# A change to a kernel

A Trainium2 kernel in Tile. Each change is traced through the code before it is run; then its result is given, and at the end why.

## The inputs

From the reference program:

~~~python
D_MODEL = 1024
BATCH = 1
SEQ = 512
DEPTH = 1
DEC_BATCH = 8
DEC_SEQ = 4
PAST_LEN = 2048
PAGE_SIZE = 128
RW_HEAD = 64
RW_HEADS = (D_MODEL // 2) // RW_HEAD
RW_WIDTH = RW_HEADS * RW_HEAD
W_LORA = 64
A_LORA = 64
G_LORA = 128
RW_GN_EPS = 64e-5
RW_SHIFT = 3 * RW_WIDTH + W_LORA + A_LORA + G_LORA
NSA_HEAD = 64
NSA_HEADS = (D_MODEL // 2) // NSA_HEAD
NSA_KV = 2
NSA_HPG = NSA_HEADS // NSA_KV
NSA_WIDTH = NSA_HEADS * NSA_HEAD
NSA_KV_COLS = NSA_KV * NSA_HEAD
NSA_SCALE = NSA_HEAD ** -0.5
CMP_STRIDE = 16
CMP_LEN = 2 * CMP_STRIDE
CMP_HID = 128
SEL_BLOCK = 64
SEL_TOPK = 16
WINDOW = 512
Q_BLOCK = 128
D_FF = 2816
N_IN = RW_SHIFT + NSA_WIDTH + 6 * NSA_KV_COLS + 3 * NSA_HEADS + 2 * D_MODEL
ALPHA = (2 * DEPTH) ** 0.25
BETA = (8 * DEPTH) ** -0.25
LN_EPS = 1e-5
NEG_INF = -1e30
BIG = 1e9
kernel_name = 'hybrid_rwkv7_nsa_macaron_deepnorm_step'
~~~

The reference program's inputs, by name, type and shape:

~~~text
x_prompt: float32 [1, 512, 1024]
x_sample: float32 [8, 4, 1024]
c_prompt: float32 [1, 1024]
c_sample: float32 [8, 1024]
cache_kv_cmp: float32 [1, 160, 128, 2, 2, 64]
cache_kv_sel: float32 [1, 160, 128, 2, 2, 64]
state_kv_win: float32 [1, 8, 512, 2, 2, 64]
state_wkv: float32 [1, 8, 8, 64, 64]
state_shift: float32 [1, 8, 1792]
page_table: int32 [8, 16]
w_ada: float32 [1, 1024, 9216]
b_ada: float32 [1, 9216]
ln_g: float32 [1, 3, 1024]
ln_b: float32 [1, 3, 1024]
ffn_w_gate: float32 [1, 2, 1024, 2816]
ffn_w_up: float32 [1, 2, 1024, 2816]
ffn_w_down: float32 [1, 2, 2816, 1024]
w_in: float32 [1, 1024, 5144]
b_in: float32 [1, 5144]
rw_mu: float32 [1, 1792]
rw_w0: float32 [1, 512]
rw_w2: float32 [1, 64, 512]
rw_a0: float32 [1, 512]
rw_a2: float32 [1, 64, 512]
rw_g2: float32 [1, 128, 512]
rw_k_k: float32 [1, 512]
rw_k_a: float32 [1, 512]
rw_r_k: float32 [1, 8, 64]
rw_ln_w: float32 [1, 512]
rw_ln_b: float32 [1, 512]
nsa_phi_pe: float32 [1, 2, 32, 64]
nsa_phi_w1: float32 [1, 2, 32, 64, 128]
nsa_phi_w2: float32 [1, 2, 128, 64]
w_out_a: float32 [1, 512, 1024]
w_out_b: float32 [1, 512, 1024]
w_o: float32 [1, 1024, 1024]
~~~

## The kernel

This version passes the check below. Parts that the changes do not touch are left out, as marked.

~~~python
import math
from contextlib import ExitStack
import numpy as np
import concourse.bass as bass
import concourse.tile as tile
from concourse import mybir
F32 = mybir.dt.float32
F32R = mybir.dt.float32r
I32 = mybir.dt.int32
AF = mybir.ActivationFunctionType
ALU = mybir.AluOpType
AX = mybir.AxisListType
PSUM = bass.MemoryType.PSUM
D = 1024
KT = D // 128
NP = 512
NB = 8
NT = 4
NS = NB * NT
TOK = NP + NS
# ... lines 21 to 45 left out
FF_PARTS = [(0, 8), (8, 15), (15, 22)]
def _constants():
    p = np.arange(128)
    c = {}
    c["ident"] = np.eye(128)
    c["ones_d"] = np.full((128, 128), 1.0 / D)
    same64 = (p[:, None] // 64) == (p[None, :] // 64)
    c["blk"] = same64 * 1.0
    c["blkm"] = same64 / 64.0
    incl = same64 & (p[:, None] <= p[None, :])
    strict = same64 & (p[:, None] < p[None, :])
    c["tri"] = np.concatenate([incl, strict], 1) * 1.0
    s = p % 64
    t = np.arange(64)
    c["mA"] = (s[:, None] < t[None, :]) * 1.0
    c["mE"] = (s[:, None] <= t[None, :]) * 1.0
    c["m16"] = ((s[:, None] // 16 == t[None, :] // 16) & (s[:, None] < t[None, :])) * 1.0
    sel = np.zeros((128, 15, 128))
    for k in range(15):
        sel[16 * (p // 16) + k, k, p] = 1.0
    c["sel16"] = sel.reshape(128, -1)
    t16 = np.arange(16)
    c["i16"] = (p[:, None] % 16 == t16[None, :]) * 1.0
    c["mX32"] = ((p[:, None] % 32) // 16 == np.arange(2)[None, :]) * 1.0
    t32 = np.arange(32)
    c["mW"] = ((p[:, None] % 32 >= 16) & (t32[None, :] < 16)) * 1.0
    c["i64"] = (s[:, None] == t[None, :]) * 1.0
    c["diag"] = np.where(p[None, :] <= p[:, None], 0.0, NEG)
    n = np.arange(32)
    ok = np.stack([(16 * n[None, :] + 31 <= 128 * qt + p[:, None]) & (n[None, :] < 31) for qt in range(4)], 1)
    c["cmask"] = np.where(ok, 0.0, NEG).reshape(128, -1)
    c["cvalid"] = (ok * 1.0).reshape(128, -1)
    q32 = p % 32
    sb = (q32[:, None] // 4 == t32[None, :] // 4)
    c["tri4"] = np.concatenate([sb & (q32[:, None] <= t32[None, :]), sb & (q32[:, None] < t32[None, :])], 1) * 1.0
# ... lines 81 to 87 stand in the diff
    rt = (p % 16) // 4
    new = []
    for r in range(2):
        m = (t32[None, :] // 4 == 4 * r + b4[:, None]) & (t32[None, :] % 4 <= rt[:, None])
        new.append(np.where(m, 0.0, NEG))
    c["newmask"] = np.concatenate(new, 1)
    c["winmask"] = np.where(np.arange(4)[None, :] > rt[:, None], 0.0, NEG)
    c["gsum"] = (p[:, None] // 4 == p[None, :] // 4) * 1.0
    rr = []
    for r in range(2):
        rr.append((q32[:, None] // 4 == 4 * r + b4[None, :]) & (q32[:, None] % 4 == rt[None, :]))
    c["grow"] = np.concatenate(rr, 1) * 1.0
    hd = (p % 32) // 16 * 4 + p % 4
    c["gparts"] = (q32[:, None] == np.arange(24)[None, :]) * 1.0
    c["hmask"] = np.repeat(hd[:, None] == np.arange(8)[None, :], 3, 1) * 1.0
    groups = {"g": ["ident"], "s": ["ones_d"],
              "a": ["diag", "cmask", "cvalid", "gparts"],
              "q": ["newmask", "winmask", "gsum", "grow", "hmask"],
              "r": ["tri", "blk", "tri4"],
              "t": ["mA", "mE", "m16", "sel16", "i16", "mX32", "mW", "i64", "mG4", "i32", "bmask", "blkm"]}
    offs, span, cols, o = {}, {}, [], 0
    for gname, names in groups.items():
        o0 = o
        for k in names:
            v = np.asarray(c[k], np.float32).reshape(128, -1)
            offs[k] = (gname, o - o0, o - o0 + v.shape[1])
            cols.append(v)
            o += v.shape[1]
        span[gname] = (o0, o)
    return np.ascontiguousarray(np.concatenate(cols, 1)), offs, span
CONSTS, COFF, CSPAN = _constants()
def build(tc, I, O, upto=99, dbg=None):
    nc = tc.nc
    V, S, T, G, SY = nc.vector, nc.scalar, nc.tensor, nc.gpsimd, nc.sync
    es = ExitStack()
# ... lines 123 to 142 left out
    def sm(shape=(128, 512), tag="sm"):
        return smp.tile([128, 512], F32, tag=tag, name=nm("sm"))
    def mm():
        return mmp.tile([128, 2, 512], F32, tag="mm", name=nm("mm"))
    def evict(out, in_):
        cnt["ev"] += 1
        if cnt["ev"] % 2:
            S.copy(out, in_)
        else:
            V.tensor_copy(out, in_)
    def mul(out, a, b):
        V.tensor_tensor(out, a, b, ALU.mult)
    def add(out, a, b):
        V.tensor_tensor(out, a, b, ALU.add)
    def sub(out, a, b):
        V.tensor_tensor(out, a, b, ALU.subtract)
    def stt(out, a, s, b, o0, o1):
        V.scalar_tensor_tensor(out, a, s, b, o0, o1)
    def ts(out, a, s1, s2, o0=ALU.mult, o1=ALU.add):
        V.tensor_scalar(out, a, s1, s2, o0, o1)
    def act(out, in_, f, bias=None, scale=1.0, accum_out=None):
# ... lines 164 to 168 left out
        S.activation(out, in_, f, scale=scale, **kw)
    def dump(name, ap):
        if dbg is not None and name in dbg:
# ... lines 172 to 181 left out
    def C(k):
        g_, a, b = COFF[k]
        return cgrp[g_][:, a:b]
# ... lines 185 to 208 left out
    def load_raw(src, eng=None):
        raw = wp.tile([128, wn], F32, tag="raw", name=nm("raw"), bufs=4)
        a, b = src.shape[1], src.shape[2]
        v = raw[:, :a * b].rearrange("p (a b) -> p a b", a=a)
        (eng or SY).dma_start(v, src)
        return v
    def split(raw, hl=None):
# ... lines 216 to 219 left out
        hi, lo = hl
        hv = hi[:, :a * b].rearrange("p (a b) -> p a b", a=a)
        lv = lo[:, :a * b].rearrange("p (a b) -> p a b", a=a)
        S.copy(hv, raw)
        sub(lv, raw, hv.bitcast(F32))
        return hv, lv
    def load_w(src, hl=None):
        return split(load_raw(src), hl)
    def wview(w, r0, r1, c0, c1):
        return w[r0:r1, c0:c1].rearrange("(k p) n -> p k n", p=128)
    def dense(ps, w, xs, nk, m=128, cut=272):
        hv, lv = w
        cols = [(0, 0, cut), (1, cut, TOK - cut)]
        for k in range(nk):
            xh, xl = xs(k)
            for j, (ww, xx) in enumerate(((hv, xh), (hv, xl), (lv, xh))):
# ... lines 236 to 238 left out
    def dense_half(pss, ws, xs, nk, c0, n):
        for k in range(nk):
            xh, xl = xs(k)
            for ps, (hv, lv) in zip(pss, ws):
                for j, (ww, xx) in enumerate(((hv, xh), (hv, xl), (lv, xh))):
# ... lines 244 to 259 left out
    def gather(b):
        raws[b] = []
        for c in range(4):
            graw = p0.tile([128, 1024], F32, tag="graw", name=nm("graw"), bufs=G_BUFS)
            ins = G.indirect_dma_start(out=graw, out_offset=None, in_=ctab,
# ... lines 265 to 272 left out
    for a in range(4):
        (SY if a % 2 else S).dma_start(pt[32 * a:32 * a + 32],
# ... lines 275 to 278 left out
    for a in range(4):
        G.iota(p31i[32 * a:32 * a + 32], [[0, 1]], base=a, channel_multiplier=4)
    V.tensor_scalar(p31i, p31i, 31, None, ALU.bitwise_and)
    V.tensor_scalar(idx, pt, 32, None, ALU.mult)
# ... lines 283 to 286 left out
    ident = C("ident")
    def c_prep(b, c):
# ... lines 289 to 293 left out
        ins = S.copy(xh[:, c], tr)
        cuts[b] = ins.ins
        (G if c in (C_POOL if b else C_POOL0) else V).tensor_tensor(xl[:, c], tr, xh[:, c].bitcast(F32), ALU.subtract)
# ... lines 297 to 305 left out
    G.memset(peT[:, 32:], 0.0)
    SY.dma_start(peT[:, 0:32], I["phi_pet"])
    pbs = sm()
    for v in range(2):
        for o in range(2):
            if v == 0:
                raw = load_raw(w1t[v, o])
            else:
                with tc.issue_after(halved):
                    raw = load_raw(w1t[v, o], S)
            cut = S.copy(w1h[:, v, o], raw).ins
            halved = cut if v == 0 else halved
            W1_ENG(V, G).tensor_tensor(w1l[:, v, o], raw, w1h[:, v, o].bitcast(F32), ALU.subtract)
            for jj in range(8):
                c, q = 16 * v + 8 * o + jj, 32 * (jj % 4)
                T.matmul(pbs[q:q + 32, 128 * v:128 * v + 128], peT[:, c:c + 32], raw[:, jj, :],
                         start=(o == 0 and jj < 4), stop=(o == 1 and jj > 3), tile_position=(0, q))
# ... lines 323 to 325 left out
    for v in range(2):
        T.matmul(pbs[:, 4 * v:4 * v + 4], pbr[:, 128 * v:128 * v + 128],
                 ident.rearrange("p (a b) -> p a b", a=4)[:, :, 0], start=True, stop=True)
    V.tensor_reduce(pebias, pbs[:, 0:8].rearrange("p (v a) -> p v a", v=2), AX.X, ALU.add)
    gather(1)
    def c_mm(b, v, jj):
# ... lines 332 to 336 left out
        for o in range(2):
            for j, (ww, xx) in enumerate(((w1h, xh), (w1l, xh), (w1h, xl))):
# ... lines 339 to 351 left out
    def c_out(b, ge, tile_=c_tile):
        ps = sm()
# ... lines 354 to 359 left out
        S.dma_start(kcd[:, :, b, :], kv.rearrange("p (v n) -> p v n", v=2))
# ... lines 361 to 377 left out
    V.tensor_copy(onesr, C("ones_d"))
# ... lines 379 to 383 left out
    def rows(dst, r, src, n):
        SY.dma_start(dst[r:r + n, :], src.rearrange("(r p) -> r p", p=128))
# ... lines 386 to 401 left out
    for h in range(2):
# ... lines 403 to 405 left out
        for j in range(7):
            T.transpose(tps[:, j * NB:(j + 1) * NB], sh_raw[:, j * 128:(j + 1) * 128], ident[:NB, :NB])
# ... lines 408 to 412 left out
    for k in range(KT):
        T.transpose(tps[:, k * 9:k * 9 + 9], sil[:, k * 128:(k + 1) * 128], ident[:9, :9])
# ... lines 415 to 417 left out
    T.transpose(tps[:, 0:120], rv0[0:120, :], ident[:120, :120])
    T.transpose(tps[:, 128:206], rv1[0:78, :], ident[:78, :78])
    V.tensor_copy(pv[:, 0:120], tps[:, 0:120])
    V.tensor_copy(pv[:, 128:206], tps[:, 128:206])
    ts(hpv[:, 0:4], pcol(A0, 4), 0.5, None, ALU.mult, ALU.bypass)
    ts(hpv[:, 4:8], pcol(KA_, 4), 0.5, None, ALU.mult, ALU.bypass)
    ts(hpv[:, 8:12], pcol(KA_, 4), -0.5, 1.0)
    ts(hmg, pcol(BMG, 16), 0.5, None, ALU.mult, ALU.bypass)
    ts(qb8, pcol(BQ, 4), 0.125, None, ALU.mult, ALU.bypass)
    w_ada = I["w_ada"][0]
    def ada(mods, pool_, tag):
        nq = 2 * len(mods)
        hold = {}
        def step(k):
# ... lines 432 to 434 left out
            for i, m in enumerate(mods):
                for h in range(2):
                    q = 2 * i + h
                    T.matmul(hold["ps"][32 * q:32 * q + 32, :], silT[:, k, :], raws_[i][:, h * 512:(h + 1) * 512],
                             start=(k == 0), stop=(k == KT - 1), tile_position=(0, 32 * q))
# ... lines 440 to 450 left out
        def finish():
            np_ = 32 * nq
            row = pool_.tile([128, D], F32, tag=tag, name=nm(tag), bufs=4)[:, 0:512]
            S.copy(row[:np_], hold["ps"][:np_])
            ps2 = sm()
            p2v = ps2.rearrange("p (c q n) -> p c q n", c=4, q=4)
            for c in range(4):
                T.transpose(p2v[:, c, 0:nq, :].rearrange("p q n -> p (q n)"), row[:np_, c * 128:(c + 1) * 128],
                            ident[:np_, :np_])
            for i, m in enumerate(mods):
                for h in range(2):
                    add(modT[:, m, 4 * h:4 * h + 4, :], p2v[:, :, 2 * i + h, 0:9],
                        pv[:, B_ADA + m * 8 + 4 * h:B_ADA + m * 8 + 4 * h + 4].unsqueeze(2).to_broadcast([128, 4, 9]))
# ... lines 464 to 466 left out
                if m in (2, 5, 8):
                    ts(mv, mv, 1.0, 0.5 / ALPHA, ALU.add, ALU.mult)
        return [lambda k=k: both(k) for k in range(KT + 1)] + [finish]
    def x_in(qt):
        m = 128 if qt < 4 else NS
        xr = wp.tile([128, D], F32, tag="raw", name=nm("raw"), bufs=4)
        src = I["x_prompt"][0, qt * 128:(qt + 1) * 128, :] if qt < 4 else I["x_sample"].rearrange("b t d -> (b t) d")
        SY.dma_start(xr[:m], src)
        for hf in range(2):
            tps = sm()
            for c in range(4):
                k = 4 * hf + c
                T.transpose(tps[:, c * 128:c * 128 + m], xr[:m, k * 128:(k + 1) * 128], ident[:m, :m])
# ... lines 480 to 482 left out
    def sel_rows():
        G.iota(p64i, [[0, 1]], base=0, channel_multiplier=1)
        with tc.issue_after(cuts[2]):
            for h in range(2):
                S.dma_start(pt8[64 * h:64 * h + 64].rearrange("p (c b) -> p c b", c=8),
                            bass.AP(ptab.tensor, NB * h, [[0, 64], [2 * NB, 8], [1, NB]]))
        with tc.issue_after(preps[5, 0]):
            V.tensor_scalar(p64i, p64i, 63, None, ALU.bitwise_and)
            V.tensor_scalar(idx8, pt8, 64, None, ALU.mult)
# ... lines 492 to 507 left out
    def mod_sample(out, x, sc, sh, k):
        V.tensor_tensor(bt(out), bt(x), modT[:, sc, k, 1:9].unsqueeze(2).to_broadcast([128, NB, NT]), ALU.mult)
        V.tensor_tensor(bt(out), bt(out), modT[:, sh, k, 1:9].unsqueeze(2).to_broadcast([128, NB, NT]), ALU.add)
    HT, NL = TOK // 2, TOK - 256
    def ln_prep(wk, k, h, run):
# ... lines 513 to 528 left out
        if k == KT - 2:
            res = []
            for tag, a in zip("zq", run):
                hi, lo = t_(tag + "h", F32R), t_(tag + "l", F32R)
                S.copy(hi, a)
                sub(lo, a, hi.bitcast(F32))
                res.append((hi, lo))
            return res
        return None
    def ln_sums(st, k, parts):
        for ps, xs_ in zip(st, parts or ()):
            for j, xx in enumerate(xs_):
                T.matmul(ps[:, 0:HT], onesr if len(xs_) == 2 else onesr.bitcast(F32), xx,
                         start=(k == KT - 2 and j == 0), stop=(k == KT - 1))
    def ln_scale(wk, st):
# ... lines 544 to 546 left out
        sub(rstd, q, rstd)
        act(rstd, rstd, AF.Sqrt, bias=eps_ln)
        V.reciprocal(rstd, rstd)
        mul(mr, m, rstd)
        return rstd, mr
    def layer_norm(wk, i, u, nsc, nsh):
        gs = wk.tile([128, KT, 2], F32, tag="gs", name=nm("gs"))
        mul(gs[:, :, 0], pcol(LNG + 8 * i, 8), modT[:, nsc, :, 0])
        mul(gs[:, :, 1], pcol(LNB + 8 * i, 8), modT[:, nsc, :, 0])
        add(gs[:, :, 1], gs[:, :, 1], modT[:, nsh, :, 0])
        def step(h, sc, k):
            rstd, mr = sc
            cs, m = slice(HT * h, HT * h + HT), HT - NS * h
            n = xT[:, k, cs]
            mul(n, n, rstd)
            if k < 2:
                sub(n, n, mr)
            else:
                G.tensor_tensor(n, n, mr, ALU.subtract)
# ... lines 566 to 570 left out
            S.copy(u[0][:, k, cs], uf)
            sub(u[1][:, k, cs], uf, u[0][:, k, cs].bitcast(F32))
# ... lines 573 to 576 left out
    class LayerNormOut:
        def __init__(self, wk, i):
            self.wk, self.t, self.i = wk, {}, i
            self.gb = [wk.tile([128, D], F32, name=f"lno{j}") for j in range(2)]
            for t, name in zip(self.gb, ("ln_g", "ln_b")):
                src = I[name][0, i]
                SY.dma_start(t, bass.AP(src.tensor, src.offset, [[0, 128], [1, D]]))
            fx = [yap.tile([128, 4 * TOK], dt, tag=f"yah{j}", name=f"lnx{j}") for j, dt in enumerate((F32R, F32))]
            self.rows, self.lhs = fx[0][:, 0:D], fx[0][:, D:D + NL]
# ... lines 586 to 635 left out
        def close(self):
# ... lines 637 to 641 left out
            for j, tag in enumerate("zq"):
                hi, lo = [lnp.tile([128, NL], F32R, tag=tag + c_, name=nm("lh")) for c_ in "hl"]
# ... lines 644 to 648 left out
            A, B, sg, lhs = slice(0, 64), slice(64, 128), self.sg, self.lhs
# ... lines 650 to 703 left out
    def last_product(load, xs, nk, gm, wk, between, final=None):
        ws, sc = [], []
# ... lines 706 to 732 left out
    def ffn(i, u, gm, wk, todo, early, mid, down_slots, between, lnw=None, final=None):
# ... lines 734 to 744 left out
        for f0, f1 in FF_PARTS:
# ... lines 746 to 758 left out
            for f in range(f0 + len(hs), f1):
                pg, pu = mm(), mm()
                ws = [load_w(src) for src in gate_up(i, f)]
# ... lines 762 to 834 left out
        ps = mm()
        dense(ps, w, usrc(u), KT, m=n, cut=256)
# ... lines 837 to 839 left out
        ps = proj(MG0 + s_ * D + n * 128)
        g_ = p_()
        hb = hmg[:, 8 * s_ + n:8 * s_ + n + 1]
        act(v256(g_), pr(ps), AF.Tanh, bias=hb, scale=0.5)
# ... lines 844 to 892 left out
        ps = proj(KV0 + j * 128)
# ... lines 894 to 897 left out
        act(v256(t), pr(ps), AF.Identity, bias=pcol(BKV + j))
# ... lines 899 to 929 left out
    def prompt_compress(v):
        x2 = ap_.tile([128, 1024], F32, tag="pp", name=nm("x2"), bufs=3)[:, 0:512]
        x2 = x2.rearrange("p (g n j) -> p g n j", g=2, n=32)
        for g in range(2):
            src = kvt[0, v][64 * g:64 * g + 64, 0:NP].rearrange("p (n j e) -> p n j e", n=32, e=2)
            for e in range(2):
                evict(x2[64 * e:64 * e + 64, g], src[:, :, :, e])
        ps = sm()
# ... lines 938 to 948 left out
        ps = sm()
# ... lines 950 to 968 left out
        ps = mm()
# ... lines 970 to 977 left out
        act(v256(gT), pr(ps), AF.Identity, bias=gb_)
# ... lines 979 to 993 left out
        ps = sm()
# ... lines 995 to 1001 left out
        st = ap_.tile([128, 2, 8], F32, tag="stc", name=nm("stc"), bufs=2)
# ... lines 1003 to 1020 left out
        ps = mm()
# ... lines 1022 to 1025 left out
        st = ap_.tile([128, 4], F32, tag="st", name=nm("st"), bufs=4)
# ... lines 1027 to 1035 left out
    def prompt_transposes(i, br, qt):
# ... lines 1037 to 1039 left out
        for g in range(2):
# ... lines 1041 to 1044 left out
            src = tps.rearrange("p (k q) -> p k q", k=4)[:, 0:qt + 1]
# ... lines 1046 to 1065 left out
        ps = proj(j * 128)
# ... lines 1067 to 1113 left out
    def samp_cmp(r):
        h = {}
        ps = sm()
        for b4 in range(4):
            T.matmul(ps[rows_of(b4), 0:128], qrows(4 * r + b4), kcv[r][0][:, b4, :], start=True, stop=True,
                     tile_position=(0, 32 * b4))
        st = sp.tile([128, 2], F32, tag="sts", name=nm("sts"), bufs=2)
# ... lines 1121 to 1129 left out
    def samp_cmp2(r, h):
        pc = h["pc"]
        ps = sm()
# ... lines 1133 to 1144 left out
        ts(h["smk"], sc[:, 0:NSEL], -1.0, NEG, ALU.not_equal, ALU.mult)
        tps = sm()
        T.transpose(tps[:, 0:128], pc[:, 1:129], ident)
# ... lines 1148 to 1157 left out
    def chunk_keys(raws_):
        kks = []
        for pr_ in range(2):
            tps = sm()
            for q in range(4):
                T.transpose(tps[:, q * 128:(q + 1) * 128], raws_[2 * pr_ + q // 2][:, q % 2, 0:128], ident)
# ... lines 1164 to 1167 left out
    def chunk_scores(r, br, c, h, kks):
# ... lines 1169 to 1171 left out
        if c is None:
            ps = sm()
            for b4 in range(4):
                T.matmul(ps[rows_of(b4), 0:32], qrows(4 * r + b4), ksn[:, br - 1, :], start=True, stop=True,
                         tile_position=(0, 32 * b4))
            add(e, ps[:, 0:32], C("newmask")[:, r * 32:(r + 1) * 32])
        else:
            ps = sm()
            for b4 in range(4):
                T.matmul(ps[rows_of(b4), 0:256], qrows(4 * r + b4), kks[b4 // 2][:, (b4 % 2) * 256:(b4 % 2) * 256 + 256],
                         start=True, stop=True, tile_position=(0, 32 * b4))
            if br == 1:
                V.tensor_tensor(e.rearrange("p (j k q) -> p j k q", j=2, q=32),
                                ps[:, 0:256].rearrange("p (j k q) -> p j k q", j=2, q=32),
                                h["smk"][:, 4 * c:4 * c + 4].unsqueeze(1).unsqueeze(3).to_broadcast([128, 2, 4, 32]),
                                ALU.add)
            else:
                S.copy(e, ps[:, 0:256])
                if c == 0:
                    ev = e.rearrange("p (j q) -> p j q", j=2)[:, :, 0:2]
                    add(ev, ev, C("winmask").rearrange("p (q j) -> p j q", j=2))
        st = sp.tile([128, 4], F32, tag="sto", name=nm("sto"), bufs=6)
# ... lines 1194 to 1198 left out
        if s_["m"] is not None:
            stt(s_["l"], s_["l"], st[:, 2:3], st[:, 1:2], ALU.mult, ALU.add)
# ... lines 1201 to 1203 left out
    def chunk_weights(c, e):
        tps = sm()
        pT = sp.tile([128, 256], F32, tag="spT", name=nm("spT"), bufs=2)
        if c is None:
            T.transpose(tps[:32, 0:128], e, ident)
            evict(pT[:32, 0:128], tps[:32, 0:128])
        else:
            for j in range(2):
                T.transpose(tps[:, j * 128:(j + 1) * 128], e[:, j * 128:(j + 1) * 128], ident)
            evict(pT, tps[:, 0:256])
        return pT
    def chunk_values(r, br, c, h, raws_, st, first_, pT):
# ... lines 1216 to 1226 left out
        else:
            stt(s_["acc"], s_["acc"], st[:, 2:3], acc[:, 0:128], ALU.mult, ALU.add)
    def samp_out(r, h):
        ps = sm()
        T.matmul(ps[:, 0:24], C("grow")[0:32, r * 128:(r + 1) * 128], gts, start=True, stop=True)
        gm = sp.tile([128, 24], F32, tag="gm", name=nm("gm"))
        mul(gm, ps[:, 0:24], C("hmask"))
# ... lines 1234 to 1236 left out
        ts(yr, yr, gr_[:, 0:1], None, ALU.mult, ALU.bypass)
        for br in (1, 2):
            s_ = h[br]
            V.reciprocal(s_["l"], s_["l"])
            mul(gr_[:, br:br + 1], gr_[:, br:br + 1], s_["l"])
            stt(yr, s_["acc"], gr_[:, br:br + 1], yr, ALU.mult, ALU.add)
        tps = sm()
        T.transpose(tps[:, 0:128], yr, ident)
# ... lines 1245 to 1249 left out
    def sample_steps():
# ... lines 1251 to 1258 left out
        for n, un in enumerate(units):
# ... lines 1260 to 1267 left out
            yield
# ... lines 1269 to 1271 left out
            yield
        chunk_values(*pend)
        for r in range(2):
            samp_out(r, hr[r])
            yield
# ... lines 1277 to 1320 left out
    for n, _ in enumerate(prompt_steps()):
# ... lines 1322 to 1331 left out
    for i in range(4):
        S.copy(ybh[0][:, i, :], yb[:, i, :])
        sub(ybh[1][:, i, :], yb[:, i, :], ybh[0][:, i, :].bitcast(F32))
# ... lines 1335 to 1341 left out
    SY.dma_start(w2e[64:65, :], I["rw_w0"][0].unsqueeze(0))
# ... lines 1343 to 1346 left out
    G.memset(tw[64:65, :], 1.0)
# ... lines 1348 to 1356 left out
    def rt(shape, tag, bufs=1, dt=F32):
        return (rp if tag in ("e", "sraw", "sig", "ar", "wce", "s0T") else rq).tile(list(shape), dt, tag=tag, name=nm(tag), bufs=bufs)
    def ee():
        return rt([128, TOK], "e", NE)
    gate_tile[0] = ee
    def ff(shape):
        return rt(shape, "f", NF)
# ... lines 1364 to 1369 left out
    def bc(ap, shape):
        return ap.to_broadcast(list(shape))
    def head_sums(mat, src):
        ps = mm()
        for h in range(2):
            T.matmul(ps[:, h, 0:272], mat, src[:, 272 * h:272 * h + 272], start=True, stop=True)
        return ps
    def rw_front(ht, d):
        hs = slice(ht * 128, (ht + 1) * 128)
        xr, xk, xv = ee(), ee(), ee()
        for t, j in ((xk, 4 + ht), (xr, ht), (xv, 8 + ht)):
            SY.dma_start(t, xdr[j])
        sraw = rt([64, NB, 2, 64], "sraw", 2)
# ... lines 1383 to 1386 left out
        sig = rt([128, 5, 128], "sig")
        ps = mm()
# ... lines 1389 to 1396 left out
        yield
        ta = ee()
        ps = mm()
        for h in range(2):
            R = slice(64 - 64 * h, 128 - 64 * h)
            T.matmul(ps[:, h, 0:272], a2t[R, hs], xwa[R, 272 * h:272 * h + 272], start=True, stop=True)
        act(v272(ta), halves(ps), AF.Tanh, bias=hpv[:, ht:ht + 1], scale=0.5)
        sq = ee()
        act(sq, xk, AF.Square, scale=pcol(KK_ + ht))
        yield
        ps = head_sums(C("blk"), sq)
# ... lines 1408 to 1411 left out
        stt(kk, xk, pcol(KK_ + ht), y0, ALU.mult, ALU.mult)
        yield
        wm1, wc, wi = ee(), ee(), ee()
        for tb in range(2):
            ps = sm()
            for t2 in range(2):
                T.matmul(ps[:, t2 * 256:(t2 + 1) * 256], sig[:, 2 * tb + t2, :], C("tri"), start=True, stop=True)
# ... lines 1419 to 1421 left out
        ps = sm()
        T.matmul(ps[:, 0:64], sig[0:32, 4, :], C("tri4")[0:32, :], start=True, stop=True)
        for dst, e, sgn in ((wm1, 1, -CDEC), (wc, 0, -CDEC), (wi, 0, CDEC)):
            act(dst[:, NP:], ps[:, 32 * e:32 * e + 32], AF.Exp, scale=sgn)
        yield
        km = ee()
        ts(km, ta, hpv[:, 4 + ht:5 + ht], hpv[:, 8 + ht:9 + ht])
        G.tensor_tensor(km, km, xk, ALU.mult)
        mul(rn, rn, sq)
        ts(rn, rn, -0.5, 1.5)
        mul(kk, kk, rn)
        ts(ta, ta, 0.5, 0.5)
        yield
        be, ka = ee(), ee()
        ar = rt([128, 2, TOK], "ar", 2)
        mul(ar[:, 0, :], wm1, kk)
        mul(be, kk, ta)
        mul(be, be, wi)
        mul(ar[:, 1, :], wc, xr)
        mul(ka, km, wi)
        rk = ee()
        G.tensor_tensor(rk, xr, km, ALU.mult)
        yield
        wce = rt([128, 16], "wce", 2)
# ... lines 1446 to 1448 left out
        for b in range(NB):
            T.transpose(tps[:, b * 64:(b + 1) * 64], sraw[:, b].rearrange("p h j -> p (h j)"), ident[:64, :64])
        s0T = rt([128, NB, 64], "s0T", 3)
        S.copy(s0T, tps.rearrange("p (b i) -> p b i", b=NB))
        d.update(ar=ar, be=be, ka=ka, xv=xv, wce=wce, s0T=s0T, rk=rk)
        yield
    def rw_prompt(ht, d):
        ar, be, ka, xv, wce, y = (d[k] for k in ("ar", "be", "ka", "xv", "wce", "y"))
        mA, mE = C("mA"), C("mE")
        sel = C("sel16").rearrange("p (k q) -> p k q", k=15)
        av = rt([128, 4, 2, 2, 64], "av")
        bE = rt([128, 4, 2, 2, 64], "bE", 2)
        kt_ = ff([128, 4, 2, 64])
        vt = ff([128, 4, 2, 64])
        at = ff([128, 4, 2, 64])
        btm = ff([128, 4, 2, 64])
        ft = ff([128, 4, 2, 64])
        def products(lhs, o1_, o2_):
            pss = [sm() for _ in range(2)]
            for cp in range(4):
                for c2 in range(2):
                    c0 = cp * 128 + c2 * 64
                    for h in range(2):
                        H = slice(64 * h, 64 * h + 64)
                        T.matmul(pss[h][64 * c2:64 * c2 + 64, cp * 128:(cp + 1) * 128], lhs[H, c0:c0 + 64],
                                 ar[H, :, c0:c0 + 64], start=True, stop=True)
            for h in range(2):
                pvw = pss[h].rearrange("p (c e t) -> p c e t", c=4, e=2)
                mul(o1_[:, :, h, :], pvw[:, :, 0, :], bc(mA.unsqueeze(1), [128, 4, 64]))
                mul(o2_[:, :, h, :], pvw[:, :, 1, :], bc(mE.unsqueeze(1), [128, 4, 64]))
        def by_token(src, dst):
            tps = sm()
            for cp in range(4):
                T.transpose(tps[:, cp * 128:(cp + 1) * 128], src[:, cp * 128:(cp + 1) * 128], ident)
            S.copy(dst, tps.rearrange("p (c h j) -> p c h j", c=4, h=2))
        products(be, at, bE[:, :, :, 1, :])
        at8 = at.rearrange("p c h t -> p (c h) t")
        d16 = ff([128, 8, 64])
        mul(d16, at8, bc(C("m16").unsqueeze(1), [128, 8, 64]))
        dd = rt([128, 8, 16], "dd")
        V.tensor_reduce(dd, d16.rearrange("p q (b t) -> p q t b", b=4), AX.X, ALU.add)
        x16 = rt([128, 8, 16], "x16", 2)
        V.tensor_copy(x16, bc(C("i16").unsqueeze(1), [128, 8, 16]))
        tmp = rt([128, 8, 16], "t16", 2)
        yield
        products(ka, btm, ft)
        for k4 in range(4):
# ... lines 1496 to 1500 left out
            for k_ in range(nk):
# ... lines 1502 to 1504 left out
                mul(tmp[:, :, 0:n], ab, bc(x16[:, :, k:k + 1], [128, 8, n]))
                sub(x16[:, :, k + 1:], x16[:, :, k + 1:], tmp[:, :, 0:n])
            if k4 < 3:
                by_token(*((ar[:, 0, :], av[:, :, :, 0, :]), (be, bE[:, :, :, 0, :]), (xv, vt))[k4])
            yield
        x32 = rt([128, 8, 2, 16], "x32", 2)
        mul(x32, bc(x16.unsqueeze(2), [128, 8, 2, 16]),
            bc(C("mX32").unsqueeze(1).unsqueeze(3), [128, 8, 2, 16]))
        x32f = x32.rearrange("p q b t -> p q (b t)")
        t32 = rt([128, 8, 32], "t32", 2)
        V.transpose(t32.rearrange("p q t -> p (q t)"), x32f.rearrange("p q t -> p (q t)"))
        ps = sm()
        for q in range(8):
            cp, h = q // 2, q % 2
            for c2 in range(2):
                P = slice(64 * c2, 64 * c2 + 64)
                T.matmul(ps[P, q * 64:q * 64 + 64], btm[P, cp, h, :], vt[P, cp, h, :], start=True, stop=True)
        S.copy(av[:, :, :, 1, :], ps.rearrange("p (c h i) -> p c h i", c=4, h=2))
        yield
        w1 = rt([128, 8, 32], "w1", 2)
        ps = sm()
        for pg in range(4):
            R = slice(32 * pg, 32 * pg + 32)
            o = 32 * (pg % 2)
            for q in range(8):
                T.matmul(ps[R, q * 32:q * 32 + 32], at8[R, q, o:o + 32], t32[R, q, :], start=True, stop=True,
                         tile_position=(32 * pg, 32 * pg))
        mul(w1, ps[:, 0:256].rearrange("p (q t) -> p q t", q=8), bc(C("mW").unsqueeze(1), [128, 8, 32]))
        yield True
        ps = sm()
        for pg in range(4):
            R = slice(32 * pg, 32 * pg + 32)
            for q in range(8):
                T.matmul(ps[R, q * 32:q * 32 + 32], w1[R, q, :], x32f[R, q, :], start=True, stop=True,
                         tile_position=(32 * pg, 32 * pg))
        sub(x32f, x32f, ps[:, 0:256].rearrange("p (q t) -> p q t", q=8))
        t32b = rt([128, 8, 32], "t32", 2)
        V.transpose(t32b.rearrange("p q t -> p (q t)"), x32f.rearrange("p q t -> p (q t)"))
        x64 = ff([128, 8, 64])
        for c2 in range(2):
            a, b = 64 * c2, 64 * c2 + 32
            G.memset(x64[b:b + 32, :, 0:32], 0.0)
            G.tensor_copy(x64[a:a + 32, :, 0:32], x32f[a:a + 32])
            G.tensor_copy(x64[b:b + 32, :, 32:64], x32f[b:b + 32])
        by_token(ka, kt_)
        yield True
        w21 = rt([128, 8, 32], "w1", 2)
        ps = sm()
        for c2 in range(2):
            a, b = 64 * c2, 64 * c2 + 32
            for q in range(8):
                T.matmul(ps[b:b + 32, q * 32:q * 32 + 32], at8[a:a + 32, q, 32:64], t32b[a:a + 32, q, :],
                         start=True, stop=True, tile_position=(a, b))
            evict(w21[b:b + 32], ps[b:b + 32, 0:256].rearrange("p (q t) -> p q t", q=8))
        yield True
        ps = sm()
        for c2 in range(2):
            a, b = 64 * c2, 64 * c2 + 32
            for q in range(8):
                T.matmul(ps[a:a + 32, q * 32:q * 32 + 32], w21[b:b + 32, q, :], x32f[b:b + 32, q, :],
                         start=True, stop=True, tile_position=(b, a))
            act(x64[a:a + 32, :, 32:64], ps[a:a + 32, 0:256].rearrange("p (q t) -> p q t", q=8), AF.Copy, scale=-1.0)
        yield
        u1 = ff([128, 8, 64])
        u2 = ff([128, 8, 64])
        ps = mm()
        for q in range(8):
            cp, h = q // 2, q % 2
            for c2 in range(2):
                P = slice(64 * c2, 64 * c2 + 64)
# ... lines 1575 to 1579 left out
        yield
        im = ff([128, 4, 2, 64])
        rh = ff([128, 4, 2, 64])
        ps = mm()
        for cp in range(4):
            for h in range(2):
                for c2 in range(2):
                    P = slice(64 * c2, 64 * c2 + 64)
# ... lines 1588 to 1590 left out
        arv = ar[:, 1, 0:NP].rearrange("p (c s t) -> p c s t", c=4, s=2)
        for c2 in range(2):
            sub(im[:, :, c2, :], bc(C("i64").unsqueeze(1), [128, 4, 64]), pvw[:, c2, :, 0, :])
            sub(rh[:, :, c2, :], arv[:, :, c2, :], pvw[:, c2, :, 1, :])
        yield
        nd = ff([128, 4, 2, 64])
        wcv = wce[:, 0:8].rearrange("p (c s) -> p c s", s=2)
        ps = mm()
        for cp in range(4):
            for h in range(2):
                for c2 in range(2):
                    P = slice(64 * c2, 64 * c2 + 64)
# ... lines 1603 to 1605 left out
        for c2 in range(2):
            mul(nd[:, :, c2, :], ps[:, c2, 0:256].rearrange("p (c i) -> p c i", c=4),
                bc(wcv[:, :, c2:c2 + 1], [128, 4, 64]))
        yield
# ... lines 1610 to 1612 left out
        sst = ff([128, 8, 64])
        V.tensor_copy(sst[:, 0, :], ndf[:, 0, :])
        pso = mm()
        for c in range(1, 8):
            ps = sm()
            for h in range(2):
                H = slice(64 * h, 64 * h + 64)
                T.matmul(ps[H, 0:64], imf[H, c, :], sst[H, c - 1, :], start=True, stop=True)
            stt(sst[:, c, :], ps[:, 0:64], wce[:, c:c + 1], ndf[:, c, :], ALU.mult, ALU.add)
            if c < 5:
                cp = c - 1
                for h in range(2):
                    for c2 in range(2):
                        P = slice(64 * c2, 64 * c2 + 64)
                        o = pso[64 * h:64 * h + 64, c2, cp * 64:(cp + 1) * 64]
                        T.matmul(o, vt[P, cp, h, :], ft[P, cp, h, :], start=True, stop=False)
                        T.matmul(o, u2[P, 2 * cp + h, :], bE[P, cp, h, 1, :], start=False, stop=True)
            if c == 5:
                S.copy(y[:, 0:NP].rearrange("p (c s t) -> p s c t", c=4, s=2),
                       pso[:, :, 0:256].rearrange("p s (c t) -> p s c t", c=4))
            yield
        ps = sm()
        for c in range(1, 8):
            for h in range(2):
                H = slice(64 * h, 64 * h + 64)
                T.matmul(ps[H, c * 64:(c + 1) * 64], sst[H, c - 1, :], rhf[H, c, :], start=True, stop=True)
        add(y[:, 64:NP], y[:, 64:NP], ps[:, 64:])
        yield
        tps = sm()
        T.transpose(tps[:64, 0:128], sst[:, 7, :], ident)
        so = rt([64, 2, 64], "so")
        V.tensor_copy(so, tps[:64, 0:128].rearrange("p (h j) -> p h j", h=2))
        SY.dma_start(O["new_wkv_prompt"][0, 0, 2 * ht:2 * ht + 2].rearrange("h i j -> i h j"), so)
    def rw_sample(ht, d):
# ... lines 1647 to 1719 stand in the diff
        sos = rt([64, NB, 2, 64], "sraw", 2)
        for hb in range(2):
            tps = sm()
            for b in range(4):
                T.transpose(tps[:64, b * 128:(b + 1) * 128], s0T[:, 4 * hb + b, :], ident)
            S.copy(sos[:, 4 * hb:4 * hb + 4], tps[:64].rearrange("p (b h j) -> p b h j", b=4, h=2))
        for h in range(2):
            SY.dma_start(O["new_wkv_sample"][0, :, 2 * ht + h].rearrange("b i j -> i b j"), sos[:, :, h])
        yield
        bon = ee()
        brk = rt([128, 128], "brk")
        ts(brk, C("blk"), pcol(RK_ + ht), None, ALU.mult, ALU.bypass)
        ps = head_sums(brk, d["rk"])
        mul(v272(bon), halves(ps), v272(xv))
        yield
        ps = head_sums(g2t[:, ht * 128:(ht + 1) * 128], sgd)
        gw = ee()
        act(v272(gw), halves(ps), AF.Identity, scale=pcol(GNW + ht))
        stt(v272(bon), v272(bon), pcol(GNB + ht), halves(ps), ALU.add, ALU.mult)
        d.update(bon=bon, gw=gw)
    def rw_tail(ht, d):
        y, gw, bon = d["y"], d["gw"], d["bon"]
        ps = head_sums(C("blkm"), y)
        sub(v272(y), v272(y), halves(ps))
        sq = ee()
        act(sq, y, AF.Square)
        mul(gw, gw, y)
        yield
        ps = head_sums(C("blkm"), sq)
        rs, r2 = ee(), sq
        act(v272(rs), halves(ps), AF.Abs_reciprocal_sqrt, bias=eps_gn)
        act(r2, rs, AF.Square)
        stt(v272(r2), halves(ps), eps_gn, v272(r2), ALU.add, ALU.mult)
        mul(gw, gw, rs)
        ts(r2, r2, -0.5, 1.5)
        mul(gw, gw, r2)
        yield
        add(gw, gw, bon)
        S.copy(yah[0][:, ht, :], gw)
        sub(yah[1][:, ht, :], gw, yah[0][:, ht, :].bitcast(F32))
        yield
    def rw_head(ht):
        d = {}
        yield from rw_front(ht, d)
# ... lines 1764 to 1766 left out
        while live:
# ... lines 1768 to 1774 left out
            yield small
        yield from rw_tail(ht, d)
    def wob_steps():
        for n in range(KT):
            if n in (2, 3):
                for j4 in (2 * n - 4, 2 * n - 3):
                    m = min(4, RW_TILES - 4 * j4)
                    tps = sm()
                    for j in range(m):
                        T.transpose(tps[:9, j * 128:(j + 1) * 128], lastc[:, 4 * j4 + j, :], ident)
                    so = ff([9, 512])
                    S.copy(so[:, 0:m * 128], tps[:9, 0:m * 128])
                    cols = slice(512 * j4, 512 * j4 + m * 128)
# ... lines 1788 to 1793 left out
            g_ = rt([128, TOK], "gst", 2)
            SY.dma_start(g_, gdr[1, n])
            w = split(raw)
            for h in range(2):
                cs = slice(HT * h, HT * h + HT)
                ps = sm()
                dense_half([ps], [w], lambda k: (ybh[0][:, k, :], ybh[1][:, k, :]), 4, HT * h, HT)
                stt(g_[:, cs], g_[:, cs], 1.0, ps[:, 0:HT], ALU.add, ALU.mult)
                if h == 0:
                    yield
            mbd[n] = dp.tile([128, TOK], F32, name=f"mbd{n}")
            G.dma_start(mbd[n], g_)
            yield
# ... lines 1807 to 1839 left out
    def merge_part(ps, w, k0, k1):
        hv, lv = w
        for k in range(k0, k1):
            for j, (ww, xx) in enumerate(((hv, yah[0]), (hv, yah[1]), (lv, yah[0]))):
# ... lines 1844 to 1871 left out
    for n in range(KT):
# ... lines 1873 to 1879 left out
        stt(v272(ga), v272(u[0][:, n, :].bitcast(F32)), 1.0, halves(ps), ALU.add, ALU.mult)
        add(ga, ga, u[1][:, n, :].bitcast(F32))
        S.copy(u[0][:, n, :], ga)
        sub(u[1][:, n, :], ga, u[0][:, n, :].bitcast(F32))
        G.tensor_copy(xT[:, n, 0:1], ga[:, 0:1])
# ... lines 1885 to 1903 left out
    early = [[load_w(src, sl.pop(0)) for src in gate_up(1, f)] for f in range(2)]
# ... lines 1905 to 1933 left out
def laid_out(inputs):
    a = {name: np.asarray(inputs[name]) for name in _INS}
# ... lines 1936 to 1942 left out
    return {name: np.ascontiguousarray(v) for name, v in a.items()}
# ... lines 1944 to 1959 left out
~~~

## The check

Each version is built for the chip and then run in the instruction-level simulator with its race detector on. The run must end, and the outputs must be finite and agree with the reference within bounds. A version can fail by a data race, a semaphore race, a deadlock, NaN or inf, wrong values, a read of memory that it has not written, or a refusal by the build. The simulator fills memory that was never written with NaN and refuses most reads of bytes that still belong to an earlier tile. Tile gives a tile its slot at its first write; tiles of one tag take their slots in the order in which the code first writes them, while other ready work may be reordered; a deadlock over slots is found when the kernel is built.

## Change 1, to the kernel above

~~~diff
--- before.py
+++ after.py
@@ -81,7 +81,7 @@
     st = sb & (q32[:, None] < t32[None, :])
     ic = sb & (q32[:, None] <= t32[None, :])
     lo = sb & (q32[:, None] > t32[None, :])
-    c["mG4"] = np.concatenate([st, ic, st, ic, lo], 1) * 1.0
+    c["mG4"] = np.concatenate([st, ic, lo], 1) * 1.0
     c["i32"] = (q32[:, None] == t32[None, :]) * 1.0
     c["bmask"] = (q32[:, None] // 4 == np.arange(8)[None, :]) * 1.0
     b4 = p // 32
@@ -1647,73 +1647,66 @@
         bm = C("bmask")
         ar, be, ka, xv, wce, y, s0T = (d[k] for k in ("ar", "be", "ka", "xv", "wce", "y", "s0T"))
         HF = [slice(64 * h, 64 * h + 64) for h in range(2)]
-        HT_ = [slice(32 * h, 32 * h + 32) for h in range(2)]
-        def by_head(out, lhs, rhs, ko, mo, start=True, stop=True):
+        R = [[slice(64 * h + 32 * a, 64 * h + 32 * a + 32) for h in range(2)] for a in range(2)]
+        def by_head(out, lhs, rhs, start=True, stop=True):
             for h in range(2):
-                T.matmul(out(h), lhs(h), rhs(h), start=start, stop=stop, tile_position=(ko * h, mo * h))
-        ps = sm()
-        for j, src in enumerate((ar[:, 0, NP:], be[:, NP:], ka[:, NP:], xv[:, NP:])):
-            by_head(lambda h: ps[HT_[h], j * 64:(j + 1) * 64], lambda h: src[HF[h]],
-                    lambda h: ident[HF[h], HF[h]], 64, 32)
-        tk = rt([64, 4, 64], "tk")
-        S.copy(tk, ps[:64, 0:256].rearrange("p (a j) -> p a j", a=4))
-        ps = sm()
-        by_head(lambda h: ps[HT_[h], 0:64], lambda h: be[HF[h], NP:], lambda h: ar[HF[h], :, NP:], 64, 32)
-        by_head(lambda h: ps[HT_[h], 64:128], lambda h: ka[HF[h], NP:], lambda h: ar[HF[h], :, NP:], 64, 32)
-        by_head(lambda h: ps[HT_[h], 128:160], lambda h: ar[HF[h], 0, NP:], lambda h: be[HF[h], NP:], 64, 32)
-        gg = rt([64, 5, 32], "gg")
-        mul(gg.rearrange("p a t -> p (a t)"), ps[:64, 0:160], C("mG4")[0:64])
-        ia = rt([64, 32], "ia")
-        sub(ia, C("i32")[0:64], gg[:, 0, :])
-        yield
-        ps = sm()
-        by_head(lambda h: ps[HT_[h], 0:32], lambda h: gg[HT_[h], 0, :], lambda h: gg[HT_[h], 4, :], 32, 32)
-        by_head(lambda h: ps[HT_[h], 32:96], lambda h: gg[HT_[h], 2, :], lambda h: tk[HT_[h], 3, :], 32, 32)
-        abv = rt([64, 96], "abv")
-        V.tensor_copy(abv, ps[:64, 0:96])
-        yield
-        ps = sm()
-        by_head(lambda h: ps[HT_[h], 0:32], lambda h: abv[HT_[h], 0:32], lambda h: ia[HT_[h], :], 32, 32)
-        add(ia, ia, ps[:64, 0:32])
-        yield
-        ps = sm()
-        by_head(lambda h: ps[HF[h], 0:32], lambda h: tk[HT_[h], 0, :], lambda h: ia[HT_[h], :], 32, 64)
-        by_head(lambda h: ps[HT_[h], 64:128], lambda h: ia[HT_[h], :], lambda h: abv[HT_[h], 32:96], 32, 32)
+                T.matmul(out(h), lhs(h), rhs(h), start=start, stop=stop,
+                         tile_position=(lhs(h).start_partition(), out(h).start_partition()))
+        def each(f, out, *in_):
+            for h in range(2):
+                f(out[R[0][h]], *(x[R[0][h]] for x in in_))
+        ps = sm()
+        for w, a, src in ((0, 0, be), (0, 1, ka), (1, 0, ar[:, 0, :]), (1, 1, xv)):
+            by_head(lambda h: ps[R[a][h], w * 64:(w + 1) * 64], lambda h: src[HF[h], NP:], lambda h: ident[HF[h], HF[h]])
+        tk = rt([128, 2, 64], "tk")
+        S.copy(tk, ps[:, 0:128].rearrange("p (w j) -> p w j", w=2))
+        ps = sm()
+        for a, src in ((0, be), (1, ka)):
+            by_head(lambda h: ps[R[a][h], 0:64], lambda h: src[HF[h], NP:], lambda h: ar[HF[h], :, NP:])
+            by_head(lambda h: ps[R[a][h], 64:96], lambda h: ar[HF[h], 0, NP:], lambda h: src[HF[h], NP:])
+        gg = rt([128, 96], "gg")
+        mul(gg, ps[:, 0:96], C("mG4"))
+        ia = rt([128, 32], "ia")
+        sub(ia, C("i32"), gg[:, 0:32])
+        yield
+        ps = sm()
+        by_head(lambda h: ps[R[0][h], 0:32], lambda h: gg[R[0][h], 0:32], lambda h: gg[R[0][h], 64:96])
+        by_head(lambda h: ps[R[0][h], 32:96], lambda h: gg[R[1][h], 0:32], lambda h: tk[R[1][h], 1, :])
+        abv = rt([128, 96], "abv")
+        each(V.tensor_copy, abv, ps[:, 0:96])
+        yield
+        ps = sm()
+        by_head(lambda h: ps[R[0][h], 0:32], lambda h: abv[R[0][h], 0:32], lambda h: ia[R[0][h], :])
+        each(add, ia, ia, ps[:, 0:32])
+        yield
+        ps = sm()
+        by_head(lambda h: ps[HF[h], 0:32], lambda h: tk[R[0][h], 1, :], lambda h: ia[R[0][h], :])
+        by_head(lambda h: ps[R[0][h], 64:128], lambda h: ia[R[0][h], :], lambda h: abv[R[0][h], 32:96])
         u1T = rt([128, 32], "u1T")
         V.tensor_copy(u1T, ps[:, 0:32])
-        u2s = rt([64, 64], "u2s")
-        V.tensor_copy(u2s, ps[:64, 64:128])
+        u2s = rt([128, 64], "u2s")
+        each(V.tensor_copy, u2s, ps[:, 64:128])
         yield
         ps = sm()
         for w, lhs in enumerate((u1T, ar[:, 1, NP:])):
-            for h in range(2):
-                o = 64 * w + 32 * h
-                T.matmul(ps[o:o + 32, :], lhs[HF[h]], s0T[HF[h]].rearrange("p b i -> p (b i)"), start=True, stop=True,
-                         tile_position=(64 * h, o))
+            by_head(lambda h: ps[R[w][h], :], lambda h: lhs[HF[h]], lambda h: s0T[HF[h]].rearrange("p b i -> p (b i)"))
         wide = rt([128, NB, 64], "wide", 2)
         mul(wide, ps.rearrange("p (b i) -> p b i", b=NB), bc(bm.unsqueeze(2), [128, NB, 64]))
         sas = rt([128, 64], "sas")
         V.tensor_reduce(sas, wide.rearrange("p b i -> p i b"), AX.X, ALU.add)
-        stt(sas[:64], sas[:64], -1.0, u2s, ALU.mult, ALU.subtract)
-        yield
-        ps = sm()
-        by_head(lambda h: ps[HF[h], 0:32], lambda h: sas[HT_[h]], lambda h: gg[HT_[h], 1, :], 32, 64, stop=False)
-        by_head(lambda h: ps[HF[h], 0:32], lambda h: tk[HT_[h], 3, :], lambda h: gg[HT_[h], 3, :], 32, 64, start=False)
+        each(lambda o, a, b: stt(o, a, -1.0, b, ALU.mult, ALU.subtract), tk[:, 1, :], sas, u2s)
+        yield
+        ps = sm()
+        by_head(lambda h: ps[HF[h], 0:32], lambda h: tk[HF[h], 1, :], lambda h: gg[HF[h], 32:64])
         ps2 = sm()
-        for h in range(2):
-            R = slice(64 + 32 * h, 96 + 32 * h)
-            T.matmul(ps2[HF[h], 0:32], sas[R], C("i32")[R], start=True, stop=True, tile_position=(64 + 32 * h, 64 * h))
+        by_head(lambda h: ps2[HF[h], 0:32], lambda h: sas[R[1][h]], lambda h: C("i32")[R[1][h]])
         S.copy(y[:, NP:], ps[:, 0:32])
         add(y[:, NP:], y[:, NP:], ps2[:, 0:32])
         yield
-        wsa = rt([64, NB, 64], "wide", 2)
-        wsv = rt([64, NB, 64], "wide", 2)
-        G.tensor_tensor(wsa, bc(sas[:64].unsqueeze(1), [64, NB, 64]), bc(bm[:64].unsqueeze(2), [64, NB, 64]), ALU.mult)
-        G.tensor_tensor(wsv, bc(tk[:, 3].unsqueeze(1), [64, NB, 64]), bc(bm[:64].unsqueeze(2), [64, NB, 64]), ALU.mult)
-        ps = sm()
-        for a, w_ in ((1, wsa), (2, wsv)):
-            by_head(lambda h: ps[HF[h], :], lambda h: tk[HT_[h], a, :],
-                    lambda h: w_[HT_[h]].rearrange("p b i -> p (b i)"), 32, 64, start=(a == 1), stop=(a == 2))
+        ws = rt([128, NB, 64], "wide", 2)
+        G.tensor_tensor(ws, bc(tk[:, 1].unsqueeze(1), [128, NB, 64]), bc(bm.unsqueeze(2), [128, NB, 64]), ALU.mult)
+        ps = sm()
+        by_head(lambda h: ps[HF[h], :], lambda h: tk[HF[h], 0, :], lambda h: ws[HF[h]].rearrange("p b i -> p (b i)"))
         add(s0T, s0T, ps.rearrange("p (b i) -> p b i", b=NB))
         G.tensor_tensor(s0T, s0T, bc(wce[:, 8:16].unsqueeze(2), [128, NB, 64]), ALU.mult)
         yield
~~~

### Trace

1. The diff, hunk by hunk.
- Hunk 1: `mG4` shrinks from five 32-column masks to three (`st`, `ic`, `lo`), 96 columns. Offsets after it in group "t" shift.
- Hunk 2a: `HT_` becomes `R[a][h]`. `by_head` derives `tile_position` from `start_partition()`. A helper `each` is added.
- 2b: `tk` becomes [128,2,64], `gg` [128,96], `ia` [128,32].
- 2c: `abv` and `u2s` grow to 128 partitions and are written through `each`.
- 2d: the `s0T` products go to `ps[R[w][h]]`. The `stt` result goes into `tk[:, 1, :]`.
- 2e: two accumulating matmul pairs become single K=64 matmuls. `wsa` and `wsv` become one `ws`, tag "wide".

2. Constants. `COFF` is computed from `v.shape[1]`, so `i32`, `bmask` and `blkm` move consistently. `mul(gg, ps[:, 0:96], C("mG4"))` is 96 columns against 96. The masks depend on `q32 = p % 32`, so they hold on all four quadrants.

3. Partitions. R[0][0]=0:32, R[1][0]=32:64, R[0][1]=64:96, R[1][1]=96:128. HF[0] = R[0][0] plus R[1][0], and HF[1] = R[0][1] plus R[1][1].

4. Are the tile positions legal? The Trainium skill, "TensorE: Matmul & The Clock Gate", requires the row to equal the operands' SBUF start partition and the column to equal the output's start, at 0/32/64/96.
- `tk` products: rows 0/64, columns 0, 64, 32, 96.
- `gg[R[1][h], 0:32]` with `tk[R[1][h], 1, :]`: both start at 32 or 96, output at 0 or 64.
- `sas[R[1][h]]` with `i32[R[1][h]]`: rows 32/96, columns 0/64.
In every `by_head` call lhs and rhs share a start partition. The definition of `start_partition()` is not printed, and the verdict does not rest on it.

5. `tk` contents. (w0,a0)=be, (w0,a1)=ka, (w1,a0)=ar0, (w1,a1)=xv, each [32,64] per head. Eight matmuls cover partitions 0:128 × columns 0:128, so `S.copy(tk, ps[:, 0:128])` reads written PSUM only. The old tk0 (ar0) is `tk[R[0][h],1]`, old tk1 (be) is `tk[R[0][h],0]`, old tk2 (ka) is `tk[R[1][h],0]`, old tk3 (xv) is `tk[R[1][h],1]`.

6. `gg` contents. On R[0][h]: columns 0:32 be·ar0 under `st` (old gg0), 32:64 be·ar1 under `ic` (old gg1), 64:96 ar0·be under `lo` (old gg4). On R[1][h]: 0:32 is old gg2, 32:64 old gg3, and 64:96 is ar0·ka, finite and unused. All 128 × 96 elements are written. `ia` on R[1] rows is finite and never read again.

7. The middle products against the old code.
- gg0ᵀ·gg4 to columns 0:32 and gg2ᵀ·xv to 32:96, on R[0][h]: as before.
- `each(V.tensor_copy, abv, ...)` reads and writes partitions 0:32 and 64:96 only. `abv` is later read only at `R[0][h]`.
- `each(add, ia, ia, ps[:, 0:32])` has one PSUM input, on written rows.
- u1T: lhs `tk[R[0][h],1,:]` is ar0, output `ps[HF[h], 0:32]`, all 128 partitions. `u2s` is written and read on R[0] rows.

8. The `s0T` products. w=0 fills 0:32 and 64:96, w=1 fills 32:64 and 96:128, 512 columns each, one bank. `bmask` uses `q32`, so `sas[R[0][h]]` is the old `sas[:64]` and `sas[R[1][h]]` the old `sas[64:128]`. The `stt` has two SBUF inputs, `sas` and `u2s`, with the same start partition, 0 or 64. It overwrites ar0 in `tk[R[0][h],1,:]`. The last reader of ar0 there is the u1T matmul, earlier in the code, and Tile tracks that write-after-read.

9. The merged contractions. `tk[HF[h],1,:]` is now [sa; xv] and `gg[HF[h],32:64]` is [gg1; gg3], so K=64 gives saᵀgg1 + xvᵀgg3, the old sum. `ws` is [sa; xv] under `bmask`, and `tk[HF[h],0,:]` is [be; ka], giving beᵀwsa + kaᵀwsv. The values agree. "wide" holds two tiles per call in two slots, and each is last read before the next "wide" tile is first written, so no slot cycle arises. Space: `tk` falls from 1024 to 512 bytes per partition, `gg` from 640 to 384. The other `rt` tiles of `rw_sample` keep their per-partition bytes.

10. Does a PSUM bank take two row tiles at once? The Trainium skill, "PSUM — Partial Sum Buffer", states that different row tiles must not access one bank together, and reports the measured collision for two TensorE writes from different row tiles of one tiling mode into one bank × quadrant. Different quadrants of one bank run clean. Tile gives two TensorE instructions queue order only. Each `sm()` is one bank.
- Old code, `abv` step: both products for head h use row 32h into quadrant h, one row tile per quadrant.
- New `tk`, `gg` and `s0T` steps: quadrants 0 and 1 are written from row 0 only, quadrants 2 and 3 from row 64 only.
- - `ia` step: row 64h into quadrant 2h; u1T step: row 64h into quadrants 2h and 2h+1.
- `ps2`: row 32 into quadrants 0-1, row 96 into 2-3, no other writer. The y and final products: row 64h into HF[h].
These keep one row tile per quadrant.

11. The new `abv` step, in issue order:
- M1: (0,0), K=32, M=32, quadrant 0, columns 0:32.
- M2: (64,64), quadrant 2, columns 0:32.
- M3: (32,0), quadrant 0, columns 32:96.
- M4: (96,64), quadrant 2, columns 32:96.
M1 and M3 are 32×32 tiles on rows 0 and 32 writing quadrant 0 of one bank. M2 and M4, on rows 64 and 96, both write quadrant 2. The lines `by_head(lambda h: ps[R[0][h], 0:32], ...)` and `by_head(lambda h: ps[R[0][h], 32:96], lambda h: gg[R[1][h], 0:32], ...)` are adjacent, with no `yield` between them.

12. Is there a wait between M1 and M3? M1 needs `gg` and the PSUM slot. M3 needs `gg`, the slot and `tk`. `tk` comes from `S.copy`, which depends on the first product group, not on M1. No instruction reads M1's result before M3, since `abv` is copied after all four. The Trainium skill, "TensorE: Matmul & The Clock Gate", says matmuls start and end in program order, but those on different row groups overlap with starts about 4 ns apart. Program order therefore does not keep M3 out of the bank while M1 writes. Disjoint columns do not help, as the unit is bank × quadrant. The written-bits are harmless here: each matmul has `start=True` and overwrites its own columns.

13. Weighing. Shapes, operands, coverage and arithmetic all close, so no NaN, unwritten read or wrong formula is expected. The one fault is in the code on every schedule: M1/M3 and M2/M4 write one bank × quadrant from different row tiles with no semaphore, first met at `ht` = 0 in `rw_sample`. Forecast: the check reports a PSUM bank conflict, a data race. A pass would need an incidental wait between the pair.

Verdict before the run: it fails with a data race (chance of passing: 17 in 100).

### Result

The version failed with a data race.

~~~text
PsumBankConflict: PSUM bank conflict (core 0): PE WRITE(sm_1495_11285) and the earlier PE WRITE(sm_1495_11285) both use PSUM bank 4, partitions 0-31, and nothing orders them: the earlier instruction is PE instruction #7178 and engine PE is only synchronized with PE instructions through #7167. PSUM collision: two Tensor Engine matmuls from different row tiles (stationary operands at SBUF partitions 0 and 32, tiling mode 32x32) write the same PSUM bank quadrant (partitions 0-31 and 0-31) without ordering. The PE array runs different row tiles of one tiling mode concurrently; on trn2 this is NRT error 1004 (PSUM_COLLISION) at 4 or more fp32 columns per matmul and silently wrong sums at 1-2 columns.
Prior Instruction I-11286 :  PE Matmult wait:S[DVE_49]>=1034 out=[dt.float32@sm_1495_11285_set:[[512, 32], [1, 32]]] in=[dt.float32@gg_1489_11240_set+64:[[96, 32], [1, 32]], dt.float32@gg_1489_11240_set:[[96, 32], [1, 32]]] start_tensor_calc=True stop_tensor_calc=True tile_size=(32, 32) tile_position=(0, 0) 
Current Instruction I-11288 :  PE Matmult out=[dt.float32@sm_1495_11285_set+32:[[512, 32], [1, 64]]] in=[dt.float32@tk_1487_11229_set+4160:[[128, 32], [1, 64]], dt.float32@gg_1489_11240_set+3072:[[96, 32], [1, 32]]] start_tensor_calc=True stop_tensor_calc=True tile_size=(32, 32) tile_position=(32, 0) 
~~~

## Trying a fix

Step 11 found this fault. Its M1 is I-11286, reading `gg` at tile_position=(0, 0), and its M3 is I-11288, reading `gg` and `tk` at (32, 0). Both write sm_1495_11285, bank 4, partitions 0-31, and PE has synchronized only through #7167, before #7178. The row 64 and 96 pair needs the same cure.

~~~diff
--- before.py
+++ after.py
@@ -1672,7 +1672,9 @@
         ps = sm()
         by_head(lambda h: ps[R[0][h], 0:32], lambda h: gg[R[0][h], 0:32], lambda h: gg[R[0][h], 64:96])
-        by_head(lambda h: ps[R[0][h], 32:96], lambda h: gg[R[1][h], 0:32], lambda h: tk[R[1][h], 1, :])
+        ps2 = sm()
+        by_head(lambda h: ps2[R[0][h], 0:64], lambda h: gg[R[1][h], 0:32], lambda h: tk[R[1][h], 1, :])
         abv = rt([128, 96], "abv")
-        each(V.tensor_copy, abv, ps[:, 0:96])
+        each(V.tensor_copy, abv[:, 0:32], ps[:, 0:32])
+        each(V.tensor_copy, abv[:, 32:96], ps2[:, 0:64])
         yield
         ps = sm()
~~~

Rows 0 and 64 now write `ps`, rows 32 and 96 write `ps2`, and two live tiles never share a bank. The copies fill the same 96 columns of `abv` from written rows only. The new risk is one more `sm` slot held at once; the y step already holds two, and both are read before the `yield`. The other groups keep one row tile per quadrant. A later fault hidden by this stop remains possible. Chance of passing: 88 in 100.

The patched version passed the check.

The run confirms the cure: the pairs on rows 0 and 32 and on rows 64 and 96 now write different PSUM tiles, so no two row tiles meet in one bank quadrant there. The patched version was not run on a chip. The patch adds no wait between the products and keeps the whole change. It gives up one more `sm` slot held at once and one more copy per head. No other printed place needs the mend.

## Why change 1 failed

The deciding rule is in the Trainium skill, "PSUM — Partial Sum Buffer": matmuls from different row tiles of one tiling mode must not write one bank × quadrant unordered. Before the change both products used `HT_[h]`, which kept one row tile per quadrant.

At 32 and 64 columns that page gives error 1004, so a run of the failing version on the chip would be expected to end with it (not run).

The trace in hindsight. Steps 11 and 12 decided it, and they hold.

The message settles what step 4 left open about the unprinted `start_partition()` for the two products it names. Step 10's "Different quadrants of one bank run clean" was measured for pairs of different engines; applying it to TensorE row tiles was a guess, which holds for the check in the patched version. The page's vendor quote bars different row tiles from a whole bank, while the message judges per quadrant. The patched version still writes quadrants 0 and 2 of one bank from different rows, which the simulator pass does not settle for the chip.

Step 13's "first met at `ht` = 0" rests on left-out lines, and the message prints no `ht`. The patched version keeps the formulas, and its pass bears out the values and coverage of steps 5 to 9; the byte counts rest on the printed shapes. The message did not report M2 and M4, and the patch parts them too.

To carry over. When a change moves matmul operands to other SBUF start partitions, list row tile, bank and output quadrant for every matmul into one PSUM tile. Two row tiles of one tiling mode must not write one bank × quadrant unordered, even at disjoint columns; separate PSUM tiles, a wait or an explicit drain between them cures it.
